# Last FFN down projection: the first group of accumulating weight loads for the P3-to-P7 form is issued in two-row pieces, with matching waits in the ACT weight split

A Trainium2 kernel in raw Bass, reviewed for correctness before it was run.

## The reference

~~~python
import jax, jax.numpy as jnp
from jax import lax
import numpy as np
D_MODEL = 1024
BATCH = 1
SEQ = 512
DEPTH = 2
N_MIXERS = 2
N_GLA = (DEPTH + 1) // 2
N_POOL = DEPTH // 2
EPS = 1e-6
D_FF = 2816
GLA_HEADS = 4
GLA_KD = D_MODEL // 2
GLA_VD = D_MODEL
GLA_DK = GLA_KD // GLA_HEADS
GLA_DV = GLA_VD // GLA_HEADS
GATE_RANK = 16
GATE_TAU = 16.0
CHUNK = 64
POOL_WINDOWS = (2, 4, 8, 16)
POOL_GROUPS = len(POOL_WINDOWS)
POOL_GC = D_MODEL // POOL_GROUPS
MEM_LEN = 256
X_HEADS = 4
X_DH = D_MODEL // X_HEADS
kernel_name = "hybrid_gla_pool_macaron_memxattn"
def rmsnorm(x, g):
    xf = x.astype(jnp.float32)
    y = xf * lax.rsqrt(jnp.mean(xf * xf, axis=-1, keepdims=True) + EPS)
    return (y * g.astype(jnp.float32)).astype(x.dtype)
def swiglu_ffn(h, w_gu, w_down):
    g, u = jnp.split(h @ w_gu, 2, axis=-1)
    return (jax.nn.silu(g) * u) @ w_down
def gla_mixer(h, w_in, w_g1, w_g2, b_g, g_onorm, w_out):
    B, S, _ = h.shape
    N = S // CHUNK
    f32 = jnp.float32
    proj = h @ w_in
    q, k, v, r = jnp.split(proj, [GLA_KD, 2 * GLA_KD, 2 * GLA_KD + GLA_VD], axis=-1)
    glog = jax.nn.log_sigmoid(((h @ w_g1) @ w_g2 + b_g).astype(f32)) / GATE_TAU
    def heads(t, dh):
        return t.reshape(B, N, CHUNK, GLA_HEADS, dh).transpose(0, 3, 1, 2, 4).astype(f32)
    q = heads(q, GLA_DK) * (GLA_DK ** -0.5)
    k = heads(k, GLA_DK)
    v = heads(v, GLA_DV)
    b = jnp.cumsum(heads(glog, GLA_DK), axis=3)
    b_last = b[:, :, :, -1:, :]
    b_ref = b[:, :, :, CHUNK // 2 - 1:CHUNK // 2, :]
    A = jnp.einsum('bhnik,bhnjk->bhnij', q * jnp.exp(b - b_ref), k * jnp.exp(b_ref - b))
    causal = jnp.tril(jnp.ones((CHUNK, CHUNK), dtype=bool))
    A = jnp.where(causal, A, 0.0)
    o_intra = jnp.einsum('bhnij,bhnjv->bhniv', A, v)
    q_in = q * jnp.exp(b)
    k_st = k * jnp.exp(b_last - b)
    decay = jnp.exp(b_last[:, :, :, 0, :])
    def step(state, xs):
        qn, kn, vn, dn = xs
        o = jnp.einsum('bhik,bhkv->bhiv', qn, state)
        state = dn[..., None] * state + jnp.einsum('bhjk,bhjv->bhkv', kn, vn)
        return state, o
    xs = tuple(jnp.moveaxis(t, 2, 0) for t in (q_in, k_st, v, decay))
    s0 = jnp.zeros((B, GLA_HEADS, GLA_DK, GLA_DV), f32)
    _, o_inter = lax.scan(step, s0, xs)
    o = o_intra + jnp.moveaxis(o_inter, 0, 2)
    o = o.transpose(0, 2, 3, 1, 4).reshape(B, S, GLA_HEADS, GLA_DV)
    o = rmsnorm(o, g_onorm).reshape(B, S, GLA_VD)
    o = (o * jax.nn.silu(r.astype(f32))).astype(h.dtype)
    return o @ w_out
def causal_window_mean(u, w):
    S = u.shape[1]
    cs = jnp.cumsum(u.astype(jnp.float32), axis=1)
    cs = jnp.pad(cs, ((0, 0), (1, 0), (0, 0)))
    upper = cs[:, 1:]
    lower = jnp.pad(cs, ((0, 0), (w - 1, 0), (0, 0)))[:, :S]
    count = jnp.minimum(jnp.arange(1, S + 1), w).astype(jnp.float32)
    return (upper - lower) / count[None, :, None]
def pool_mixer(h, w_grp, b_grp, scale):
    B, S, _ = h.shape
    groups = []
    for gi, w in enumerate(POOL_WINDOWS):
        u = h[..., gi * POOL_GC:(gi + 1) * POOL_GC]
        groups.append(causal_window_mean(u, w) - u.astype(jnp.float32))
    p = jnp.stack(groups, axis=2).astype(h.dtype)
    y = jnp.einsum('bsgc,gcd->bsgd', p, w_grp) + b_grp
    return y.reshape(B, S, D_MODEL) * scale
def mem_cross_attn(h, mem_n, w_q, w_kv, w_o):
    B, S, _ = h.shape
    q = (h @ w_q).reshape(B, S, X_HEADS, X_DH)
    k, v = jnp.split(mem_n @ w_kv, 2, axis=-1)
    k = k.reshape(B, MEM_LEN, X_HEADS, X_DH)
    v = v.reshape(B, MEM_LEN, X_HEADS, X_DH)
    s = jnp.einsum('bshd,bmhd->bhsm', q, k).astype(jnp.float32) * (X_DH ** -0.5)
    p = jax.nn.softmax(s, axis=-1).astype(h.dtype)
    o = jnp.einsum('bhsm,bmhd->bshd', p, v).reshape(B, S, D_MODEL)
    return o @ w_o
def setup_inputs(seed: int = 0) -> dict:
    key = jax.random.key(seed)
    ks = iter(jax.random.split(key, 40))
    def nrm(shape, fan_in):
        return jax.random.normal(next(ks), shape, jnp.float32) * (fan_in ** -0.5)
    def gain(shape):
        return 1.0 + 0.02 * jax.random.normal(next(ks), shape, jnp.float32)
    def small(shape):
        return 0.01 * jax.random.normal(next(ks), shape, jnp.float32)
    D = D_MODEL
    return {
        "x": jax.random.normal(next(ks), (BATCH, SEQ, D), jnp.float32),
        "mem": jax.random.normal(next(ks), (BATCH, MEM_LEN, D), jnp.float32),
        "n_ffn1": gain((DEPTH, D)),
        "ffn1_w_gu": nrm((DEPTH, D, 2 * D_FF), D),
        "ffn1_w_down": nrm((DEPTH, D_FF, D), D_FF),
        "n_mix": gain((DEPTH, D)),
        "gla_w_in": nrm((N_GLA, D, 2 * GLA_KD + 2 * GLA_VD), D),
        "gla_w_g1": nrm((N_GLA, D, GATE_RANK), D),
        "gla_w_g2": nrm((N_GLA, GATE_RANK, GLA_KD), GATE_RANK),
        "gla_b_g": small((N_GLA, GLA_KD)),
        "gla_onorm": gain((N_GLA, GLA_DV)),
        "gla_w_out": nrm((N_GLA, GLA_VD, D), GLA_VD),
        "pool_w": nrm((N_POOL, POOL_GROUPS, POOL_GC, POOL_GC), POOL_GC),
        "pool_b": small((N_POOL, POOL_GROUPS, POOL_GC)),
        "pool_scale": gain((N_POOL, D)),
        "n_xattn": gain((DEPTH, D)),
        "n_mem": gain((DEPTH, D)),
        "x_w_q": nrm((DEPTH, D, D), D),
        "x_w_kv": nrm((DEPTH, D, 2 * D), D),
        "x_w_o": nrm((DEPTH, D, D), D),
        "n_ffn2": gain((DEPTH, D)),
        "ffn2_w_gu": nrm((DEPTH, D, 2 * D_FF), D),
        "ffn2_w_down": nrm((DEPTH, D_FF, D), D_FF),
        "n_final": gain((D,)),
    }
def reference(x, mem, n_ffn1, ffn1_w_gu, ffn1_w_down, n_mix, gla_w_in, gla_w_g1,
              gla_w_g2, gla_b_g, gla_onorm, gla_w_out, pool_w, pool_b, pool_scale,
              n_xattn, n_mem, x_w_q, x_w_kv, x_w_o, n_ffn2, ffn2_w_gu, ffn2_w_down,
              n_final):
    for i in range(DEPTH):
        x = x + 0.5 * swiglu_ffn(rmsnorm(x, n_ffn1[i]), ffn1_w_gu[i], ffn1_w_down[i])
        h = rmsnorm(x, n_mix[i])
        j = i // N_MIXERS
        if i % N_MIXERS == 0:
            mix = gla_mixer(h, gla_w_in[j], gla_w_g1[j], gla_w_g2[j], gla_b_g[j],
                            gla_onorm[j], gla_w_out[j])
        else:
            mix = pool_mixer(h, pool_w[j], pool_b[j], pool_scale[j])
        x = x + mix
        x = x + mem_cross_attn(rmsnorm(x, n_xattn[i]), rmsnorm(mem, n_mem[i]),
                               x_w_q[i], x_w_kv[i], x_w_o[i])
        x = x + 0.5 * swiglu_ffn(rmsnorm(x, n_ffn2[i]), ffn2_w_gu[i], ffn2_w_down[i])
    return rmsnorm(x, n_final)
_drawn_inputs = setup_inputs
def setup_inputs(seed=0):
    import zlib
    import numpy as np
    out = dict(_drawn_inputs(seed))
    spreads = {}
    factors = {'n_ffn1': 4.032,
     'gla_b_g': 8.0,
     'gla_onorm': 5.109,
     'pool_b': 8.0,
     'pool_scale': 19.359,
     'n_xattn': 8.0,
     'n_mem': 8.0,
     'n_ffn2': 6.351,
     'n_final': 8.442}
    for name, (base, spread) in spreads.items():
        noise = np.random.default_rng([zlib.crc32(name.encode()), seed]).standard_normal(out[name].shape)
        drawn = base * np.exp(spread * noise) if base else spread * noise
        out[name] = __import__('jax').numpy.asarray(drawn.astype(out[name].dtype))
    for name, factor in factors.items():
        out[name] = (out[name] * factor).astype(out[name].dtype)
    return out
~~~

## The kernel before

This version passed the check below.

Parts that the change does not touch are left out, as marked.

~~~python
from collections import namedtuple
from contextlib import ExitStack
import concourse.bass as bass
from concourse import mybir
F32 = mybir.dt.float32
F32R = mybir.dt.float32r
I32 = mybir.dt.int32
ALU = mybir.AluOpType
ACT = mybir.ActivationFunctionType
AX_X = mybir.AxisListType.X
P = 128
KB = 1024
def trunk(nc, io, out):
    _, SEQ, D = io.x.shape
    MEM = io.mem.shape[1]
    D_FF = io.ffn1_w_down.shape[1]
    T = SEQ // P
    C = D // P
    FC = D_FF // P
    HEADS = 4
    DK = D // 2 // HEADS
    DV = D // HEADS
    RANK = io.gla_w_g1.shape[2]
    TAU = 16.0
    CH = 64
    DH = D // HEADS
    MT = MEM // P
    EPS = 1e-6
    WINDOWS = (2, 4, 8, 16)
    PAD = WINDOWS[-1]
    RUNS = (1, 1, 2, 1)
    COLS = 256
    assert (SEQ, D, DK, DV, MT, FC) == (512, 1024, P, 2 * P, 2, 22)
    FEEDS = (0, 3, 4, 7)
    HALF = FC // 2
    HALF_GROUPS = ((0, 6), (6, 5))
    KH, TH = C // 2, SEQ // 2
    PLAIN_FIRST = (4, 2, 2, 2)
    PRODUCTS = 7
    P1, P5, P6, P4, P2, P7, P3 = range(PRODUCTS)
    SPOT = {P1: 0, P5: 1, P6: 2, P2: 3, P7: 4, P3: 5, P4: 7}
    SUM_OF = {P5: 0, P7: 1, P6: 2, P4: 3}
    SUM_STEP = {P5: 1, P7: 1, P6: 2, P4: 3}
    X_SUM_OF = {P5: 0, P6: 1, P7: 2, P3: 3}
    LEADING = (P1, P5, P6, P2)
    X_BACK = (11, 13, 15, 17)
    DOWN_ORDER = (P1, P2, P5, P6, P3, P7, P4)
    DOWN_GROUPS = ((0, 4), (4, 4), (8, 3))
    DOWN_TILES = ((0, 2), (2, 2), (4, 2), (6, 2), (8, 2), (10, 1))
    PER = len(DOWN_TILES)
    LAST_TILE = PER * PRODUCTS
    BY_BLOCK = LAST_TILE - 4
    POSTS = {P1: ((0, 0, 1), (1, 0, 1)), P2: ((0, 0, -1), (1, 0, -1)), P5: ((2, 1, 1), (3, 1, 1)),
# ... lines 54 to 78 left out
    def place_ffn(n):
        for part in range(RUNS[n]):
# ... lines 81 to 91 left out
            if seven(n):
                for k in range(LAST_TILE):
                    place(("tile", n, k), 2, sum(map(len, POSTS.values())) if k == 0 else 0, 1, loads=int(k < 6))
                placed["plain"] += 1
                return
            for pair in range(C // 2):
                for g, (_, rows) in enumerate(HALF_GROUPS):
                    place(("down", n, part, pair, g), 2, 2 if g == 1 else 0, rows)
    def place_cross_keys(i):
        for pair in range(4):
# ... lines 102 to 104 left out
    CROSS_ORDER = ((("xq", 0), ("xq", 1), ("xq", 2), ("xq", 3), ("xv", 0, 0), ("xv", 0, 1), ("xv", 1, 0), ("xv", 1, 1),
# ... lines 106 to 117 left out
    GLA_ORDER = ("Q0", "K0", ("V", 0, 0), ("V", 0, 1), "R0", "R1", "c0", "Q1", "K1", "R2", "c1", ("V", 1, 0), "t1",
# ... lines 119 to 149 left out
    SLOTS = len(slot_end)
# ... lines 151 to 162 left out
    def split_runs_before(n):
        return sum(not seven(i) for i in range(n))
    def tile(i, q):
        return PER * DOWN_ORDER.index(i) + q
    def down_out(n, part):
        if n == 3:
            return OUTS
        return at[("tile", n, 0) if seven(n) else ("down", n, part, 0, 0)].out
    def down_part(n):
        return PARTS if n == 3 else at["tile", n, 0].part
    def first_tile(n):
        return SLOTS if n == 3 else at["tile", n, 0].slot
    def down_area(n):
        return DOWN_AREA if n == 3 else area[first_tile(n)]
# ... lines 177 to 180 left out
    OUTS, PARTS, DOWN_AREA = placed["outs"], placed["parts"], placed["plain"] % 2
    TRANSFERS = transfers_before(len(mixed_slots))
    H_BASE = {0: 0, 1: 8, 2: 16, 3: 24, 4: 32, 6: 40, 7: 48}
    ctx = ExitStack()
    with ctx:
        def sb(name, shape, dt=F32):
            return ctx.enter_context(nc.sbuf_tensor(name, shape, dt))
        def sem(name):
            return ctx.enter_context(nc.semaphore(name))
        x = sb("x", [P, C, SEQ])
        with ExitStack() as early:
            xg_blocks = early.enter_context(nc.sbuf_tensor("xg_blocks", [P, C // 2, SEQ], F32))
            early.enter_context(nc.sbuf_tensor("between_blocks", [P, MT, D], F32))
            x_turned = early.enter_context(nc.sbuf_tensor("x_turned", [P, T, SEQ], F32))
        with ExitStack() as last_run:
            w_chain = last_run.enter_context(nc.sbuf_tensor("w_chain", [P, HALF, SEQ], F32))
        h_hi, h_lo = sb("h_hi", [P, C, SEQ], F32R), sb("h_lo", [P, C, SEQ], F32R)
        TURNED = (0, 2)
        o_scratch = nc.dram_tensor("o_scratch", [len(TURNED), T, DV, P], F32).ap()
        x_scratch = nc.dram_tensor("x_scratch", [SEQ, D], F32).ap()
        mem_scratch = nc.dram_tensor("mem_scratch", [D, MEM], F32).ap()
        BY_BLOCKS = ((0, 0), (0, 1), (0, 2), (0, 3), (1, 0), (1, 1))
        p_scratch = nc.dram_tensor("p_scratch", [len(BY_BLOCKS), T, MEM, P], F32).ap()
        rms_scratch = nc.dram_tensor("rms_scratch", [T, P], F32).ap()
# ... lines 205 to 210 left out
        with nc.sbuf_tensor("acc_parts", [P, 2, SEQ], F32R) as acc_parts:
# ... lines 212 to 229 left out
        NR = sum(r.shape[0] for r in rows)
# ... lines 231 to 238 left out
        def region(name, offset, shape, dt=F32):
            with ExitStack() as e:
                if offset:
                    e.enter_context(nc.sbuf_tensor(f"below_{name}", [P, offset // 4], F32))
                return e.enter_context(nc.sbuf_tensor(name, shape, dt))
# ... lines 244 to 259 left out
        S = region("S", 52 * KB, [P, 2, DV])
# ... lines 261 to 263 left out
        GR = 2 * RANK
# ... lines 265 to 292 left out
        STORED_BY_ACT = ((0, 3), (1, 1))
# ... lines 294 to 309 left out
        BAND = P + PAD
# ... lines 311 to 328 left out
        ps = ctx.enter_context(nc.psum_tensor("ps", [P, 8, 512], F32))
# ... lines 330 to 356 left out
        OPENED = 16
        T1_OPENED, T3_OPENED = 16 * len(rows), 112
        OUTER_LOADED = 16 * transfers_before(len(mixed_slots))
        FORM_SUMS = OPENED + 16 * len(FEEDS)
        TOKEN_SQUARES = ((0, 0), (0, 1), (1, 0), (1, 1), (1, 2), (1, 3), (0, 2), (0, 3))
# ... lines 362 to 364 left out
        FEED_AFTER = (1, 4, 5)
        X_COUNTED = (5, 6)
        AFTER_SEVEN = {1: 0, 4: 1}
        X_OUT = {2: ("OUT", 1, 0), 3: ("xo", 0, 0), 7: ("xo", 1, 0)}
# ... lines 369 to 377 left out
        RMS_FEEDS = (0, 1, 3, 4, 5, 7)
        SUM_FEEDS = (1,)
        SPREAD_FEEDS = (0, 3, 4, 5, 7)
        TOK_FEEDS = (0, 2, 3, 4, 5, 6, 7)
        IN_BANK = (4, 5, 6, 2, 3, 4, 5, 6)
        FIRST = (0, 1, 2, 3, 4, 6, C)
        PIECES = len(FIRST) - 1
        BAND_BANK = (7, 4, 5, 6)
# ... lines 386 to 431 left out
        FORMS_DONE = {n: form_count(mixed_end(n, 0), P4) for n in range(4) if seven(n)}
        PRODUCTS_DONE = {n: OPENED + PRODUCTS * mixed_end(n, 0) for n in FORMS_DONE}
        CHAIN_ADDED = {0: ((sig.x_stored_even, 0), (sig.x_stored_odd, 0), (sig.x_turned, 0)),
                       1: ((sig.mem_stored, 64 * MT), (sig.tok_loaded, 32), (sig.gain_loaded, 0)),
                       3: ((sig.t1_added, T1_OPENED + 16 * TRANSFERS), (sig.p_loaded_even, 128), (sig.p_loaded_odd, 128))}
        T3_ADDED = {0: ((sig.o_loaded, 0), (sig.p_loaded_even, 0), (sig.p_loaded_odd, 0)),
                    1: ((sig.o_loaded, 80), (sig.p_loaded_even, 80), (sig.p_loaded_odd, 80)),
                    3: ((sig.t3_added, T3_OPENED + 16 * TRANSFERS), (sig.o_loaded, 96), (sig.x_turned, 48 + 80))}
        REST_LOADED = {0: (sig.mask_ready, 1), 1: (sig.gt_lo_ready, 1), 3: (sig.x_sums_ready, OPENED + KH * len(FEEDS))}
        CHAIN_LOADED = {0: ((sig.x_in_dve, 4), (sig.identity_ready, 1), (sig.consts_ready, 4)),
                        1: ((sig.gate_neg, 2), (sig.gate_log, 2), (sig.gate_ln, 2)),
                        3: ((sig.x_in_act, 4), (sig.first_w_hi, PIECES), (sig.t1_loaded, OPENED + 16 * TRANSFERS))}
        ROW_SUMS = {0: (sig.first_cols_done, 1), 1: (sig.z_biased, HEADS), 3: (sig.x_sum_step, FORM_SUMS)}
# ... lines 445 to 447 left out
        RAW_AT = {(P1, 0): 0, (P1, 1): 1, (P2, 0): 2, (P2, 1): 3, (P3, 0): 4, (P3, 1): 5}
# ... lines 449 to 469 left out
        def raw_count(n, r):
            return loaded[first_tile(n) - 2 + r % 2] + 16 * (r // 2 + 1)
        def half_columns(n, half):
            first = (half if n == 3 else 1 - half) * SEQ
            return slice(first, first + SEQ)
        def row_tokens(n, second):
            return slice(TH, SEQ) if second == (n == 3) else slice(0, TH)
        def rows_of(n, i, g):
            if (i, g) in RAW_AT:
                return wide(raw[:, raw_slot(n, RAW_AT[i, g])])[:, 0:DOWN_GROUPS[g][1], :]
            return w_rest[:]
        def down_source(n, k):
# ... lines 482 to 485 left out
            at_q = k0 - DOWN_GROUPS[g][0]
            return rows_of(n, P3 if i == P7 else i, g)[:, at_q:at_q + nrows, :]
        def down_form_source(n, k):
            i, q = DOWN_ORDER[k // PER], k % PER
# ... lines 490 to 511 left out
        def _(sp):
# ... lines 513 to 520 left out
            def load_fixed(name, weight, first_row, nrows, first_col):
                w = at[name].slot
                if name in ("Q0", "K0"):
                    taken = first_tile(0) + tile(P7, 2 * ("Q0", "K0").index(name) + 1) + 1
                else:
                    taken = w - 1 if w >= 2 else None
# ... lines 527 to 533 left out
            def load_down_products(n):
                down = (io.ffn1_w_down, io.ffn2_w_down)[n % 2][n // 2].rearrange("(k p) n -> p k n", p=P)
                w0 = first_tile(n)
                def load_rows(i, g):
                    k0, nrows = DOWN_GROUPS[g]
                    first = k0 + (HALF if i in (P2, P3) else 0)
                    done = raw_loaded[raw_slot(n, RAW_AT[i, g])] if g < 2 else REST_LOADED[n][0]
                    sp.dma_start(rows_of(n, i, g), down[:, first:first + nrows, half_columns(n, int(i == P3))])\
                      .then_inc(done, 16)
                def load_chain(g):
                    k0, nrows = DOWN_GROUPS[g]
                    sp.dma_start(w_chain[:, k0:k0 + nrows, :], down[:, k0:k0 + nrows, half_columns(n, 0)])\
                      .then_inc(CHAIN_LOADED[n][g][0], 16)
                sp.wait_ge(sig.w_lo_ready, w0 - 1)
                load_rows(P1, 0)
                sp.wait_ge(sig.w_lo_ready, w0)
                load_rows(P1, 1)
                sp.wait_ge(sig.product_done, PRODUCTS_DONE[n])
                load_chain(2)
                sp.wait_ge(sig.w_lo_ready, w0 + tile(P1, 1) + 1)
                load_rows(P2, 0)
                sp.wait_ge(sig.form_lo_ready, FORMS_DONE[n])
                load_rows(P2, 2)
                sp.wait_ge(sig.w_lo_ready, w0 + tile(P1, 3) + 1)
                load_rows(P2, 1)
                load_chain(0)
                load_chain(1)
                for g in range(3):
                    sp.wait_ge(sig.w_lo_ready, w0 + tile(P2, min(2 * g + 1, PER - 1)) + 1)
                    sp.wait_ge(CHAIN_ADDED[n][g][0], CHAIN_ADDED[n][g][1] + 32)
                    load_rows(P3, g)
# ... lines 565 to 571 left out
            def load_ffn(n):
                layer = n // 2
                gu, down = ((io.ffn1_w_gu, io.ffn1_w_down), (io.ffn2_w_gu, io.ffn2_w_down))[n % 2]
                if n == 0:
                    for r in range(PIECES):
# ... lines 577 to 582 left out
                for part in range(RUNS[n]):
                    for s in run_slots(n, part):
# ... lines 585 to 595 left out
                        if s < 2 and n > 0 and AFTER_SEVEN.get(FEEDS[n]) == n - 1:
                            sp.wait_ge(sig.w_lo_ready, first_tile(n - 1) + tile(P7, 2 * s + 1) + 1)
                        else:
                            sp.wait_ge(sig.w_lo_ready, w - 1)
# ... lines 600 to 605 left out
                    for pair in range(C // 2):
                        for g, (row, nrows) in enumerate(HALF_GROUPS):
                            load_fixed(("down", n, part, pair, g), down[layer], part * HALF + row, nrows, pair * COLS)
            def load_cross_keys(i):
                for pair in range(4):
# ... lines 611 to 652 left out
        def _(pool):
# ... lines 654 to 699 left out
            def add_squares(f, ms=None):
                for m in ms or range(C):
# ... lines 702 to 708 left out
                    else:
                        pool.wait_ge(sig.sq_added, C * (f - 1) + m)
                        nc.gpsimd.tensor_tensor(acc[:], acc[:], sq[:, m % 2, :], ALU.add).then_inc(sig.sq_added, 1)
            def turn_p(i, h):
                n = BY_BLOCKS.index((i, h))
# ... lines 714 to 759 left out
                columns_of = mem_scratch.rearrange("(b i) t -> i b t", i=32)
                for mt in range(MT):
                    pool.wait_ge(sig.blocks_ready, mt + 1)
                    for a in range(4):
                        tokens_of = slice(mt * P + 32 * a, mt * P + 32 * (a + 1))
                        pool.dma_start(columns_of[:, :, tokens_of],
                                       mem_blocks[32 * a:32 * (a + 1), mt, :].rearrange("i (b j) -> i b j", j=32))\
                            .then_inc(sig.mem_stored, 16)
            def add_outer(n, part, l):
                m, s = mixed_first[n, part] + l, l + first_mixed(n, part)
                before, sums = 16 * transfers_before(m), outer_sums[l % 2]
                up = (io.ffn1_w_gu, io.ffn2_w_gu)[n % 2][n // 2].rearrange("(k p) (g n) -> p k g n", p=P, g=2)[:, :, 1, :]
                pool.wait_ge(sig.t1_loaded, OPENED + before + 16)
                pool.wait_ge(sig.t1_added, T1_OPENED + before)
                pool.dma_start(sums[:, 0], up[:, 0:KH, s * P:(s + 1) * P], accum_op=ALU.add).then_inc(sig.t1_added, 16)
                pool.wait_ge(sig.t3_loaded, before + 16)
                pool.wait_ge(sig.t3_added, T3_OPENED + before)
                pool.dma_start(sums[:, 1], up[:, KH:, s * P:(s + 1) * P], accum_op=ALU.add).then_inc(sig.t3_added, 16)
            def add_run(n, part):
                for l in range(2, mixed_count(n, part)):
                    add_outer(n, part, l)
            def add_down_sums(n):
                down = (io.ffn1_w_down, io.ffn2_w_down)[n % 2][n // 2].rearrange("(k p) n -> p k n", p=P)
                w0 = first_tile(n)
                def add_chain(g, first, half):
                    k0, nrows = DOWN_GROUPS[g]
                    pool.dma_start(w_chain[:, k0:k0 + nrows, :], down[:, first + k0:first + k0 + nrows, half_columns(n, half)],
                                   accum_op=ALU.add).then_inc(CHAIN_ADDED[n][g][0], 16)
                pool.wait_ge(sig.product_done, PRODUCTS_DONE[n])
                pool.wait_ge(sig.form_lo_ready, FORMS_DONE[n])
                for g in range(3):
                    pool.wait_ge(CHAIN_LOADED[n][g][0], CHAIN_LOADED[n][g][1] + 16)
                    if g == 2:
                        pool.wait_ge(sig.w_lo_ready, w0 + tile(P1, 2 * g + 1) + 1)
                    add_chain(g, 0, 1)
                if n == 3:
                    pool.dma_start(final_gain[:], io.n_final.unsqueeze(0).broadcast_to([P, D])).then_inc(sig.gain_loaded, 16)
                for g in range(3):
                    pool.wait_ge(sig.w_lo_ready, w0 + tile(P5, 2 * g + 1) + 1)
                    pool.wait_ge(CHAIN_ADDED[n][g][0], CHAIN_ADDED[n][g][1] + 16)
                    add_chain(g, HALF, 1)
                def add_fourth(g):
                    pool.wait_ge(sig.w_lo_ready, w0 + tile(P6, 2 * g + 1) + 1)
                    pool.wait_ge(CHAIN_ADDED[n][g][0], CHAIN_ADDED[n][g][1] + 32)
                    add_chain(g, HALF, 0)
                def add_third(g):
                    k0, nrows = DOWN_GROUPS[g]
                    pool.wait_ge(sig.w_lo_ready, w0 + tile(P3, 2 * g + 1) + 1)
                    pool.dma_start(rows_of(n, P3, g), down[:, k0:k0 + nrows, half_columns(n, 1)], accum_op=ALU.add)\
                        .then_inc(T3_ADDED[n][g][0], 16)
                add_fourth(0)
                add_fourth(1)
                add_third(0)
                add_third(1)
                add_third(2)
                add_fourth(2)
            row = 0
            pool.wait_ge(sig.h_ready, C)
            for vec in rows:
                pool.dma_start(vec_rows[row:row + vec.shape[0], :], vec).then_inc(vec_loaded, 16)
                row += vec.shape[0]
            pool.dma_start(g1[:], io.gla_w_g1[0].rearrange("(k p) r -> p k r", p=P)).then_inc(gates_loaded, 16)
            for part in range(6):
                pool.dma_start(g2[part * RANK:(part + 1) * RANK, :], io.gla_w_g2[0]).then_inc(gates_loaded, 16)
            add_run(0, 0)
            add_down_sums(0)
            pool.wait_ge(sig.form_lo_ready, FORMS_DONE[0] + tile(P7, PER))
            pool.dma_start(mem_tok[:], io.mem[0].rearrange("(t p) d -> p t d", p=P)).then_inc(sig.mem_loaded, 16)
            pool.wait_ge(sig.norm_summed, 1)
            nc.gpsimd.memset(scan_mask[:], 1.0).then_inc(sig.scanmask_ready, 1)
            pool.wait_ge(sig.scanmask_ready, 1)
            nc.gpsimd.memset(scan_mask[:].rearrange("p (n c) -> p n c", c=P)[:, :, 0:1], 0.0)\
              .then_inc(sig.scanmask_ready, 1)
            nc.gpsimd.memset(acc[:], 0.0).then_inc(sig.at_zeroed, 1)
            pool.wait_ge(sig.norm_ready, RMS_FEEDS.index(1) + 1)
            pool.dma_start(rms_scratch.rearrange("t p -> (t p)").unsqueeze(0), rms[0:1, :]).then_inc(sig.tok_loaded, 16)
            pool.wait_ge(sig.tok_loaded, 16)
            pool.dma_start(rms_tok[:], rms_scratch.rearrange("t p -> p t"), allow_slow_non_contiguous=True)\
                .then_inc(sig.tok_loaded, 16)
            memory_store()
            store_o(0)
            load_o(0)
            store_o(2)
            pool.wait_ge(sig.mem_stored, MT * 4 * 16)
            pool.wait_ge(sig.qin_ready, HEADS)
            pool.wait_ge(sig.decay_ready, HEADS)
            pool.dma_start(mem_cols[0][:], mem_scratch.rearrange("(c p) t -> p c t", p=P)).then_inc(sig.mem_loaded, 16)
            load_o(2)
            add_squares(2)
            for h in range(HEADS):
                turn_p(0, h)
            add_squares(3)
# ... lines 852 to 873 left out
        def _(pe):
# ... lines 875 to 1115 left out
            def half_down(n, part):
                w0, o0 = at["down", n, part, 0, 0].slot, at["down", n, part, 0, 0].out
                end = mixed_end(n, part)
                with pe.Fori(0, 2) as i:
                    for pair in range(2):
                        if pair == 1:
                            pe.wait_ge(sig.mixed_dve_step, dve_step(end - 1, C21_TAKEN))
                        for g, (k0, nrows) in enumerate(HALF_GROUPS):
                            s = 2 * pair + g
                            pe.wait_ge(sig.w_lo_ready, w0 + s + 1 + 4 * i)
                            pe.wait_ge(sig.mid_ready, FC * n + HALF * part + k0 + nrows)
                            for c in range(2):
# ... lines 1128 to 1132 left out
                                for kk in range(nrows):
                                    last = three_products(ps[:, o % 4, :], weights(area[w0 + s], kk, c),
                                                          (half_hi[:, k0 + kk, :], half_lo[:, k0 + kk, :]),
                                                          k0 + kk == 0, k0 + kk == HALF - 1)
# ... lines 1137 to 1408 left out
        def _(act):
# ... lines 1410 to 1434 left out
            def scale_x(f, kk):
                n = KH * FEEDS.index(f) + kk
                act.wait_ge(*x_final(f, kk))
                if f in AFTER_SEVEN:
                    act.wait_ge(sig.form_lo_ready, FORMS_DONE[AFTER_SEVEN[f]] + tile(P7, PER))
                    if kk >= 2:
                        act.wait_ge(sig.x_sum_step, OPENED + 4 * (n - kk) + 3 * (kk - 1))
# ... lines 1442 to 1559 left out
                scale_x(0, 2)
                split_next(at["gu", 0, 1].slot)
                x_sums_hi(0, 2)
                scale_x(0, 3)
                x_sums_hi(0, 3)
                split_next(at["gu", 0, 2].slot)
            def ffn(n, between=None):
                if n == 0:
                    opening()
                else:
                    if FEEDS[n] not in AFTER_SEVEN:
                        norm_root(FEEDS[n])
                        x_sums_hi(FEEDS[n], 3)
                    split_next(at["gu", n, 0].slot)
                    load_silu()
                for part in range(RUNS[n]):
                    mixed_run(n, part)
                    if part == 1 and between is not None:
                        between()
                    if seven(n):
                        down_products(n)
                        continue
                    f = FEED_AFTER[n]
                    for pair in range(C // 2):
                        split_next(at["down", n, part, pair, 0].slot)
                        w = at["down", n, part, pair, 1].slot
                        if part == 1:
                            feed(f, 2 * pair)
                            feed(f, 2 * pair + 1)
                            split_next(w)
                        elif pair < 3:
                            split_next(w)
                        if (n, part, pair) == (2, 1, 1):
                            band_split()
            def down_hi(n, k):
                i, q = DOWN_ORDER[k // PER], k % PER
                g, last_slot = q // 2, mixed_end(n, 0) - 1
                if (i, g) in RAW_AT:
                    r = RAW_AT[i, g]
                    act.wait_ge(raw_loaded[raw_slot(n, r)], raw_count(n, r))
                elif i == P1:
                    act.wait_ge(CHAIN_LOADED[n][2][0], CHAIN_LOADED[n][2][1] + 16)
                elif i in (P2, P3):
                    act.wait_ge(REST_LOADED[n][0], REST_LOADED[n][1] + (16 if i == P2 else 32))
                elif i == P7:
                    act.wait_ge(T3_ADDED[n][g][0], T3_ADDED[n][g][1] + 16)
                else:
                    act.wait_ge(CHAIN_ADDED[n][g][0], CHAIN_ADDED[n][g][1] + 16 * ((P5, P6, P4).index(i) + 1))
                if k < 4:
                    act.wait_ge(sig.product_done, (product_count(last_slot, P5), product_count(last_slot, P2),
                                                   product_count(last_slot, P3), PRODUCTS_DONE[n])[k])
                else:
                    act.wait_ge(sig.part_done, down_part(n) + 2 * (k - 3))
                hi_part(down_w(n, w_hi, k), down_source(n, k)).then_inc(sig.w_hi_ready, 1)
            def down_form_hi(n, k):
                i, q = DOWN_ORDER[k // PER], k % PER
                last_slot, last_row = mixed_end(n, 0) - 1, sum(DOWN_TILES[q]) - 1
                row_sums, before = ROW_SUMS[n]
                if i in (P1, P2):
                    act.wait_ge(*row_ready(n, last_row + (HALF if i == P2 else 0)))
                elif i in (P5, P4):
                    act.wait_ge(sig.mixed_dve_step, dve_step(last_slot, GATED))
                    act.wait_ge(row_sums, before + HALF)
                else:
                    act.wait_ge(row_sums, before + HALF + PER * (P6, P3, P7).index(i) + q + 1)
                in_ring = k - extra_forms(n)
                if in_ring < 0 and n == 3:
                    act.wait_ge(sig.x_turned, 48 + 16 + 64)
                elif 0 <= in_ring < 8:
                    act.wait_ge(sig.product_done, product_count(last_slot, (P5, P6, P7, P3)[in_ring // 2]))
                elif in_ring >= 8:
                    act.wait_ge(sig.part_done, down_part(n) + 2 * (k - 7 + 2 - extra_forms(n)))
                hi_part(down_forms(n, first_hi_forms, s_hi, k), down_form_source(n, k)).then_inc(sig.form_hi_ready, 1)
            def down_products(n):
                down_hi(n, 3)
                for k in range(LAST_TILE):
                    if k == 12 and n == 3:
                        nc.scalar.activation(idle[:], eps[:], ACT.Sqrt)
                    if k >= 4:
                        down_hi(n, k)
                    if k + 4 < LAST_TILE:
                        down_form_hi(n, k + 4)
                    if n < 3:
                        if k == 4 and n == 0:
                            gates_split()
                        if k == 12:
                            nc.scalar.activation(idle[:], eps[:], ACT.Sqrt)
                        if k == LAST_TILE - 2:
                            if n == 1:
                                scale_x(FEED_AFTER[n], 0)
                                scale_x(FEED_AFTER[n], 1)
# ... lines 1651 to 2107 left out
        def _(dve):
# ... lines 2109 to 2128 left out
            def sum_columns(m):
# ... lines 2130 to 2133 left out
                if m > 0:
                    dve.wait_ge(*form_lo_count(m - 1, P7))
                nc.vector.tensor_tensor(outer_sums[in_run[m] % 2][:], *outer_columns(w), ALU.add)\
                  .then_inc(sig.w_sum_ready, 1)
            def sum_three(m):
# ... lines 2139 to 2141 left out
                nc.vector.tensor_tensor(inner_sums[:, 0], quarter(mixed_slots[m], 1, 1), outer_sums[in_run[m] % 2][:, 0],
                                        ALU.add).then_inc(sig.w_sum_ready, 1)
            def sum_four(m):
                dve.wait_ge(sig.w_sum_ready, sum_count(m, 2))
                if m > 0:
                    dve.wait_ge(sig.form_lo_ready, form_count(m, P4))
                for n in range(4):
                    if m == mixed_first[n, 0]:
                        dve.wait_ge(sig.x_sum_step, OPENED + 16 * (n + 1))
                nc.vector.tensor_tensor(inner_sums[:, 1], quarter(mixed_slots[m], 1, 0), inner_sums[:, 0], ALU.add)\
                  .then_inc(sig.w_sum_ready, 1)
            def sum_x(f, kk):
# ... lines 2154 to 2166 left out
                nc.vector.scalar_tensor_tensor(x_sums[:, 3, :], x[:, kk + KH, low], gain(f, kk + KH), x_sums[:, 1, :],
                                               ALU.mult, ALU.add).then_inc(sig.x_sum_step, 1)
            def x_sums_lo(f, kk):
                n = KH * FEEDS.index(f) + kk
# ... lines 2171 to 2184 left out
            def sum_x_last(f, kk):
                low, sums = slice(0, TH), x_sums_early[:, kk]
                dve.wait_ge(sig.x_sum_step, OPENED + 4 * KH * FEEDS.index(f) + 12)
                nc.vector.scalar_tensor_tensor(sums[:, 3, :], x[:, kk + KH, low], gain(f, kk + KH), sums[:, 1, :],
                                               ALU.mult, ALU.add).then_inc(sig.x_sum_step, 1)
            def feed_last_pairs(f, pair, split_after, residual):
                if pair == 2:
# ... lines 2192 to 2212 left out
            def mixed_run(n, part):
# ... lines 2214 to 2262 left out
                def high_gated(m, s):
                    dve.wait_ge(sig.silu_done, FC * n + s + 1)
                    dve.wait_ge(sig.mixed_dve_step, dve_step(m, C22_READY))
                    if seven(n):
                        gated(mid[:, s, TH:], t[:, s % 2, TH:], sq[:, s % 2, 0:TH], s).then_inc(sig.mixed_dve_step, 1)
                        if n == 3 and s >= HALF:
                            dve.wait_ge(sig.mixed_dve_step, dve_step(m, GATED))
                            nc.vector.tensor_tensor(mid[:, s - HALF, TH:], mid[:, s - HALF, TH:], mid[:, s, TH:], ALU.add)\
                              .then_inc(sig.x_sum_step, 1)
                        return
                    nc.vector.tensor_tensor(t[:, s % 2, TH:], t[:, s % 2, TH:], sq[:, s % 2, 0:TH], ALU.mult)\
                      .then_inc(sig.mixed_dve_step, 1)
                def mid_scaled(s):
# ... lines 2276 to 2280 left out
                    if s >= HALF:
                        second = row_tokens(n, True)
                        dve.wait_ge(sig.mid_ready, FC * n + s + 1)
                        nc.vector.tensor_tensor(mid[:, s - HALF, second], mid[:, s - HALF, second], mid[:, s, second],
                                                ALU.add).then_inc(ROW_SUMS[n][0], 1)
                def half_mid_lo(s):
                    if n == 3:
# ... lines 2288 to 2381 left out
            def window_counts():
                nc.vector.memset(inv_count[:, 0, :], 1.0).then_inc(sig.counts_ready, 1)
                dve.wait_ge(sig.counts_ready, 1)
                nc.vector.tensor_tensor_scan(inv_count[:, 3, :], inv_count[:, 0, :], inv_count[:, 0, :], 0.0, ALU.mult,
                                             ALU.add).then_inc(sig.counts_ready, 1)
                dve.wait_ge(sig.counts_ready, 2)
                for g in range(4):
# ... lines 2389 to 2421 left out
            def ffn(n, between=None):
# ... lines 2423 to 2430 left out
                for part in range(RUNS[n]):
# ... lines 2432 to 2434 left out
                    def residual(m):
                        name = ("down", n, part, m // 2, 1)
                        o, c = at[name].out + m % 2, m % 2
                        bank = part_bank(name, c)
# ... lines 2439 to 2521 left out
            def second_form(n, q):
                k0, nrows = DOWN_TILES[q]
                ks, first, second = slice(k0, k0 + nrows), row_tokens(n, False), row_tokens(n, True)
                dve.wait_ge(sig.form_lo_ready, FORMS_DONE[n] + tile(P5, q) + 1)
                nc.vector.tensor_tensor(mid[:, ks, second], mid[:, ks, second], mid[:, ks, first], ALU.subtract)\
                  .then_inc(ROW_SUMS[n][0], 1)
            def fourth_form(n, q):
                k0, nrows = DOWN_TILES[q]
                ks, first, second = slice(k0, k0 + nrows), row_tokens(n, False), row_tokens(n, True)
                other = slice(HALF + k0, HALF + k0 + nrows)
                dve.wait_ge(sig.form_lo_ready, FORMS_DONE[n] + tile(P2, q) + 1)
                dve.wait_ge(ROW_SUMS[n][0], ROW_SUMS[n][1] + HALF + q + 1)
                nc.vector.tensor_tensor(mid[:, other, first], mid[:, ks, second], mid[:, other, first], ALU.subtract)\
                  .then_inc(ROW_SUMS[n][0], 1)
            def third_form(n, q):
                k0, nrows = DOWN_TILES[q]
                ks, first, second = slice(k0, k0 + nrows), row_tokens(n, False), row_tokens(n, True)
                other = slice(HALF + k0, HALF + k0 + nrows)
                dve.wait_ge(sig.form_lo_ready, FORMS_DONE[n] + tile(P1, q) + 1)
                dve.wait_ge(ROW_SUMS[n][0], ROW_SUMS[n][1] + HALF + q + 1)
                nc.vector.tensor_tensor(mid[:, ks, first], mid[:, other, second], mid[:, ks, second], ALU.subtract)\
                  .then_inc(ROW_SUMS[n][0], 1)
            def take_product(n, i, tokens_of=range(T)):
                dve.wait_ge(sig.evacuated, evacuated_after(n, i) - len(POSTS[i]))
                for tt, half, sign in POSTS[i]:
# ... lines 2547 to 2549 left out
                    if n < 3:
                        dve.wait_ge(sig.part_done, down_part(n) + 2 * tile(i, PER - 1) + j + 1)
                        first = (1 - half) * KH + 2 * j
                        now = x[:, first:first + 2, row_tokens(n, tt // 2 == 1)]
                        nc.vector.scalar_tensor_tensor(now, ps[:, bank, :].rearrange("p (c n) -> p c n", c=2), 0.5 * sign, now,
                                                       ALU.mult, ALU.add).then_inc(sig.evacuated, 1)
                        continue
                    dve.wait_ge(sig.part_done, PARTS + 2 * tile(i, PER - 1) + j + 1 if i != DOWN_ORDER[-1] else
                                PARTS + 2 * BY_BLOCK + (LAST_TILE - BY_BLOCK) * (j + 1))
                    now = token_half(tt, half)
                    nc.vector.scalar_tensor_tensor(now, ps[:, bank, :], (rms_tok if sign > 0 else rms_neg)[:, tt:tt + 1], now,
                                                   ALU.mult, ALU.add).then_inc(sig.evacuated, 1)
            def early_gained(pair):
                dve.wait_ge(sig.gain_loaded, 48 + 32)
# ... lines 2564 to 2658 left out
            def add_square(f, m):
                dve.wait_ge(sig.sq_ready, C * (f - 1) + m + 1)
                if m == 1:
                    if f > 1:
                        dve.wait_ge(sig.norm_summed, f - 1)
                        dve.wait_ge(sig.sq_added, C * (f - 1))
                    nc.vector.tensor_tensor(acc[:], square_of(f, 0), square_of(f, 1), ALU.add).then_inc(sig.sq_added, 2)
                    return
                dve.wait_ge(sig.sq_added, C * (f - 1) + m)
                nc.vector.tensor_tensor(acc[:], acc[:], square_of(f, m), ALU.add).then_inc(sig.sq_added, 1)
            def plain_residual(name, f, m):
                bank = part(name, m % 2)
                nc.vector.tensor_tensor(x[:, m, :], ps[:, bank, :], x[:, m, :], ALU.add).then_inc(sig.evacuated, 1)
                if f is not None:
                    feed(f, m)
# ... lines 2674 to 2742 left out
            def states(h):
# ... lines 2744 to 2746 left out
                for n in range(T - 1):
# ... lines 2748 to 2753 left out
                    else:
                        dve.wait_ge(sig.s_ready, 3 * h + n)
                        nc.vector.scalar_tensor_tensor(S[:, n % 2, :], S[:, (n - 1) % 2, :], decay[:, n:n + 1], update,
                                                       ALU.mult, ALU.add).then_inc(sig.s_ready, 1)
                    dve.wait_ge(sig.s_hi_ready, 3 * h + n + 1)
                    dve.wait_ge(sig.s_ready, 3 * h + n + 1)
# ... lines 2760 to 2947 left out
            def windows(g):
# ... lines 2949 to 2956 left out
                for n, step in enumerate(steps):
# ... lines 2958 to 2960 left out
                    nc.vector.tensor_tensor(dst[:, :, PAD:], src[:, :, PAD:], src[:, :, PAD - step:PAD + SEQ - step],
                                            ALU.add).then_inc(sig.window_ready, 1)
                    window_count[0] += 1
                    dve.wait_ge(sig.window_ready, window_count[0])
# ... lines 2965 to 2997 left out
            def pool_output(m):
                dve.wait_ge(sig.evacuated, at["pool"].out + m + 1)
                nc.vector.tensor_tensor(x[:, m, :], x[:, m, :], t[:, m % 2, :], ALU.add).then_inc(sig.x_ready, 1)
            def all_columns():
                dve.wait_ge(sig.cols_done, 1)
# ... lines 3003 to 3169 left out
def kernel(**inputs):
# ... lines 3171 to 3175 left out
    for name, value in inputs.items():
        array = np.ascontiguousarray(value)
        arrays[f"in_{name}"] = array
        io[name] = nc.dram_tensor(f"in_{name}", array.shape, mybir.dt.from_np(array.dtype), kind="ExternalInput").ap()
    shape = arrays["in_x"].shape
    out = nc.dram_tensor("out", shape, F32, kind="ExternalOutput").ap()
# ... lines 3182 to 3185 left out
~~~

## The change

In the last FFN (n == 3), the first group of P3 down-projection rows is turned into the P7 form by an accumulating DMA on the Pool queue. The change splits that four-row transfer into two two-row transfers. Each starts as soon as its own P3 tile has been split into high and low parts, so the first rows are ready earlier. ACT's `down_hi` waits for 16 on the first P7 tile and 32 on the second; the other groups and the other FFNs keep one transfer and a wait for 16.

~~~diff
--- before.py
+++ after.py
@@ -801,9 +801,17 @@
                 def add_fourth(g):
                     pool.wait_ge(sig.w_lo_ready, w0 + tile(P6, 2 * g + 1) + 1)
                     pool.wait_ge(CHAIN_ADDED[n][g][0], CHAIN_ADDED[n][g][1] + 32)
                     add_chain(g, HALF, 0)
+                def add_third_rows(q):
+                    pool.wait_ge(sig.w_lo_ready, w0 + tile(P3, q) + 1)
+                    pool.dma_start(rows_of(n, P3, 0)[:, 2 * q:2 * q + 2, :], down[:, 2 * q:2 * q + 2, half_columns(n, 1)],
+                                   accum_op=ALU.add).then_inc(T3_ADDED[n][0][0], 16)
                 def add_third(g):
+                    if (n, g) == (3, 0):
+                        add_third_rows(0)
+                        add_third_rows(1)
+                        return
                     k0, nrows = DOWN_GROUPS[g]
                     pool.wait_ge(sig.w_lo_ready, w0 + tile(P3, 2 * g + 1) + 1)
                     pool.dma_start(rows_of(n, P3, g), down[:, k0:k0 + nrows, half_columns(n, 1)], accum_op=ALU.add)\
                         .then_inc(T3_ADDED[n][g][0], 16)
@@ -1601,9 +1609,9 @@
                     act.wait_ge(CHAIN_LOADED[n][2][0], CHAIN_LOADED[n][2][1] + 16)
                 elif i in (P2, P3):
                     act.wait_ge(REST_LOADED[n][0], REST_LOADED[n][1] + (16 if i == P2 else 32))
                 elif i == P7:
-                    act.wait_ge(T3_ADDED[n][g][0], T3_ADDED[n][g][1] + 16)
+                    act.wait_ge(T3_ADDED[n][g][0], T3_ADDED[n][g][1] + (32 if (n, q) == (3, 1) else 16))
                 else:
                     act.wait_ge(CHAIN_ADDED[n][g][0], CHAIN_ADDED[n][g][1] + 16 * ((P5, P6, P4).index(i) + 1))
                 if k < 4:
                     act.wait_ge(sig.product_done, (product_count(last_slot, P5), product_count(last_slot, P2),
~~~

## The check

The check is the build for the chip, then a run in the instruction-level simulator with its race detector on. The run must end, and the outputs must be finite and agree with the reference within bounds. The ways it can end:

A. it passes
B. a data race: two accesses to the same memory (SBUF, PSUM or DRAM) that nothing orders, a PSUM bank conflict among them
C. a semaphore race: a wait that different increments can meet, or an increment or clear that is not ordered with a wait and can change what the wait sees
D. deadlock or hang: instructions wait on each other for ever, whether the build finds the cycle, the simulator stops, or the run times out
E. NaN or inf turns up in an output or on the way
F. wrong values: finite, but they differ from the reference by more than the check allows
G. a read of memory that was never written or still holds another tile's data, or an access out of bounds
H. the build refuses the kernel: no space, an operand or instruction that the hardware rules do not allow, or a check of the builder such as low-precision accumulation
I. the chip stops the program with an error

## The review, before the run

**Shapes and rows.** `DOWN_GROUPS[0]` is (0, 4), and `DOWN_TILES` 0 and 1 are (0, 2) and (2, 2). `add_third_rows(q)` writes rows 2q to 2q+1 of `rows_of(n, P3, 0)` and reads `down[:, 2 * q:2 * q + 2, half_columns(n, 1)]`. Together the pieces cover what the single DMA covered, with the same columns. `down_source` for P7 tile q reads the same two rows. Safe.

**Overwriting P3 rows.** `tile(P3, q)` is 24 + q, so the pieces wait for `w_lo_ready` at w0 + 25 and w0 + 26. The low part of a tile comes after its high part, so both readers of rows 0:2 are finished when piece 0 starts. P3 tile 1 may still be reading rows 2:4, which are disjoint. Piece 1 keeps the old threshold. Safe.

**Deadlock.** Pool waits for nothing later than before: the first wait is one tile earlier and the second is the old one. P3's loads and splits do not wait on `T3_ADDED`. The total rises from 16 to 32, and the largest wait is 32. No cycle found.

**Other users of the semaphore.** For n == 3, `T3_ADDED[n][0]` is `(sig.t3_added, T3_OPENED + 16 * TRANSFERS)`. Earlier increments come from the opening and from `add_outer`, which belong to runs finished by then. Groups 1 and 2 use `o_loaded` and `x_turned`, so the extra 16 does not disturb them. No later wait on `t3_added` appears in the text shown.

**Two increments in flight on `t3_added`.** This is the least trusted place. Let B be the base. Piece 0 adds 16 on completion, piece 1 adds 16 on completion, and ACT waits for B + 16 before it reads rows 0:2 for P7 tile 0. That wait is sound only if piece 1 cannot add anything before piece 0 has finished.

Between the two `dma_start` calls Pool only waits for `w_lo_ready` at w0 + 26. That count comes from splitting P3 tile 1. ACT reaches that tile (k = 25) before the first wait on `t3_added` of `down_hi` for n == 3, at k = 30, so the count says nothing about piece 0 having landed. No wait on `T3_ADDED` + 16 stands between the two issues.

Being on the same Pool queue does not help. The Trainium skill's DMA page says that two DMAs through one queue are not ordered in completion. It also says that two in-flight DMAs sharing a semaphore can satisfy a wait with a mix of their increments, and advises one semaphore per in-flight slot. So B + 16 can be reached by parts of both, while rows 0:2 still hold plain P3 values. The wait for B + 32 on tile 1 is sound, because only both pieces together reach it.

The rest of the kernel avoids this shape. `add_outer` waits `pool.wait_ge(sig.t3_added, T3_OPENED + before)` before its next accumulate on that semaphore. `add_chain` repeats on a semaphore only after its previous count. The three `T3_ADDED` groups have three separate semaphores. Several loads do share `gates_loaded`, but seven transfers make the 112 of `T3_OPENED`, which fits a wait for the whole total.

In simulated time piece 0 has about one tile's head start, and P7 tile 0 is read several tiles later. The values would probably be right, so the race detector is what should object. It should object at the ambiguous wait, before the read of rows 0:2 counts as a data race.

**Numerics and build.** Dtype, accumulate operation and queue are unchanged, and each piece is half of a transfer that was already legal. No unwritten memory is read.

A 0.10, B 0.06, C 0.80, D 0.01, E 0.005, F 0.01, G 0.005, H 0.01, I 0.00

Forecast: C

## The result

The version failed with a semaphore race.

~~~text
SemaphoreRace: Activation (I-14874) waits for semaphore $253 t3_added >= 1216, which can be met by Pool (I-1774) (incremented it to 1216) and also by Pool (I-1776) (incremented it to 1232): on hardware the wait may pass after either.
~~~

## The repair

A later version passed the same check. Against the failing version:

~~~diff
--- before.py
+++ after.py
@@ -799,19 +799,19 @@
                     pool.wait_ge(CHAIN_ADDED[n][g][0], CHAIN_ADDED[n][g][1] + 16)
                     add_chain(g, HALF, 1)
                 def add_fourth(g):
                     pool.wait_ge(sig.w_lo_ready, w0 + tile(P6, 2 * g + 1) + 1)
                     pool.wait_ge(CHAIN_ADDED[n][g][0], CHAIN_ADDED[n][g][1] + 32)
                     add_chain(g, HALF, 0)
                 def add_third_rows(q):
                     pool.wait_ge(sig.w_lo_ready, w0 + tile(P3, q) + 1)
                     pool.dma_start(rows_of(n, P3, 0)[:, 2 * q:2 * q + 2, :], down[:, 2 * q:2 * q + 2, half_columns(n, 1)],
-                                   accum_op=ALU.add).then_inc(T3_ADDED[n][0][0], 16)
+                                   accum_op=ALU.add).then_inc((T3_ADDED[n][0][0], sig.mem_loaded)[q], 16)
                 def add_third(g):
                     if (n, g) == (3, 0):
                         add_third_rows(0)
                         add_third_rows(1)
                         return
                     k0, nrows = DOWN_GROUPS[g]
                     pool.wait_ge(sig.w_lo_ready, w0 + tile(P3, 2 * g + 1) + 1)
                     pool.dma_start(rows_of(n, P3, g), down[:, k0:k0 + nrows, half_columns(n, 1)], accum_op=ALU.add)\
                         .then_inc(T3_ADDED[n][g][0], 16)
@@ -1604,19 +1604,22 @@
                 g, last_slot = q // 2, mixed_end(n, 0) - 1
                 if (i, g) in RAW_AT:
                     r = RAW_AT[i, g]
                     act.wait_ge(raw_loaded[raw_slot(n, r)], raw_count(n, r))
                 elif i == P1:
                     act.wait_ge(CHAIN_LOADED[n][2][0], CHAIN_LOADED[n][2][1] + 16)
                 elif i in (P2, P3):
                     act.wait_ge(REST_LOADED[n][0], REST_LOADED[n][1] + (16 if i == P2 else 32))
                 elif i == P7:
-                    act.wait_ge(T3_ADDED[n][g][0], T3_ADDED[n][g][1] + (32 if (n, q) == (3, 1) else 16))
+                    if (n, q) == (3, 1):
+                        act.wait_ge(sig.mem_loaded, 48 + 16)
+                    else:
+                        act.wait_ge(T3_ADDED[n][g][0], T3_ADDED[n][g][1] + 16)
                 else:
                     act.wait_ge(CHAIN_ADDED[n][g][0], CHAIN_ADDED[n][g][1] + 16 * ((P5, P6, P4).index(i) + 1))
                 if k < 4:
                     act.wait_ge(sig.product_done, (product_count(last_slot, P5), product_count(last_slot, P2),
                                                    product_count(last_slot, P3), PRODUCTS_DONE[n])[k])
                 else:
                     act.wait_ge(sig.part_done, down_part(n) + 2 * (k - 3))
                 hi_part(down_w(n, w_hi, k), down_source(n, k)).then_inc(sig.w_hi_ready, 1)
             def down_form_hi(n, k):
~~~

## Which parts matter

Each of these was run through the same check:

- only the part of the repair at lines 808 to 808 (from `accum_op=ALU.add).then_inc(T3_ADDED[n][0][0], 16)`) of the failing version: deadlocked ("DeadlockException: Deadlock detected! / simulate(): machine quiescent with 30 timeline(s) still parked — deadlock: /   core 0 I-10388: parked on DeviceAcquire { device: Engine { engine: PE, component: WAIT_STAGE }, role: OTHER, parts: DeviceParts { mask: 65535, mode: 0 } }")
- only the part of the repair at lines 1613 to 1613 (from `act.wait_ge(T3_ADDED[n][g][0], T3_ADDED[n][g][1] + (32 if (n, q) == (3`) of the failing version: failed with a semaphore race, as before

## Why

**The fault.** `add_third_rows` makes two accumulating DMAs signal one semaphore: `accum_op=ALU.add).then_inc(T3_ADDED[n][0][0], 16)` runs for q = 0 and q = 1. For n == 3 that semaphore is `sig.t3_added`, with base `T3_OPENED + 16 * TRANSFERS`.

P7 stands at index 5 of `DOWN_ORDER` and `PER` is 6, so P7 tile 0 is k = 30. There `down_hi` waits for the base plus 16. The message's 1216 makes the base 1200, which is 112 + 16 × 68. That gives `TRANSFERS` = 68 by inference, since the lines that compute it are left out. The two Pool increments that reach 1216 and 1232 are then the two pieces.

Between the two issues Pool waits only for `w_lo_ready` at w0 + 26. That count shows P3 tile 1 has been split. It says nothing about piece 0 having landed. Both pieces can be in flight when ACT waits for 1216, so either may supply the count. Piece 1 does not touch rows 0:2, which P7 tile 0 reads.

**What the repair changes.** Piece 1 now increments `sig.mem_loaded`, and the k = 31 wait becomes `act.wait_ge(sig.mem_loaded, 48 + 16)`. Only piece 0 can now bring `t3_added` from 1200 to 1216, and the wait for tile 1 tests piece 1 itself. Both transfers may still overlap. This cures the fault: each wait now names the DMA that produces the rows it reads.

**The runs of parts.** Both halves of the repair are needed.

- Moving only the increment deadlocked. In ACT's order the k = 30 wait for 1216 is met by piece 0, and the k = 31 wait for 1232 follows. On Pool, piece 1 is issued after piece 0, but its increment now goes to `mem_loaded`. Nothing shown raises `t3_added` past 1216, so ACT would stay at k = 31 and PE would lack its later weights. This chain is read from the code; the tool text names only a parked PE instruction.
- Moving only the wait left the race as before, because both pieces still feed the wait for 1216.

**Not settled.** The allocation behind `sig.mem_loaded` and one of the transfers that make up its base of 48 are left out. That the base holds rests on the repaired version passing. Another candidate keeps one semaphore and makes Pool wait for base + 16 before issuing piece 1. It gives up the overlap of the two pieces and was not run.

## On a chip

It could do harm on a chip: the Trainium skill's page "DMA: Bandwidth & Descriptors" says that completions of two DMAs in flight on one semaphore can together satisfy a wait meant for the first, and reports stale data read that way on trn2. Here ACT could split rows 0:2 before the add has finished, giving finite wrong weights for part of the P7 product. Unless Pool is held up before it, piece 0 is issued about a tile earlier, and its rows are read several tiles later, so it may seldom show; no chip run is shown.

## The review in hindsight

The review was right on both the letter and the place. The deciding step was asking what Pool waits for between the two `dma_start` calls. It found only `w_lo_ready` at w0 + 26, and placed ACT's split of that tile (k = 25) before the first `t3_added` wait of `down_hi` for n == 3, at k = 30. From there, base + 16 can be met by either piece while base + 32 needs both, which is how the tool's 1216 and 1232 line up.

It also compared the new code with `add_outer` and the calls of `add_chain`, where Pool waits for the previous count before issuing again on the same semaphore.

One side remark was looser. It treated the seven `gates_loaded` transfers as the 112 of `T3_OPENED`. The count fits, but the lines that would tie `gates_loaded` to `t3_added` are left out. The verdict did not rest on it.

## What to carry to other kernels

When one DMA is split into pieces so that a consumer can start on the first, check that an intermediate count on their semaphore can come only from that first piece. Issue order on one queue does not order completions, so where a consumer waits for only part of the total, overlapping pieces need separate semaphores, or the issuer must wait for the first before issuing the second. While the pieces can overlap, a wait for part of the total does not show which piece has landed; a wait meant for all of them must count every increment that can reach the semaphore before they have all finished. When an increment moves to another semaphore, move the matching wait with it: moving only the increment deadlocked here, and moving only the wait left the race.
